# A change to a kernel

A Trainium2 kernel in Tile. Each change is traced through the code before it is run; then its result is given, and at the end why.

## The inputs

From the reference program:

~~~python
D_MODEL = 1024
BATCH = 1
SEQ = 256
DEPTH = 2
GRID_W = 64
CTX_LEN = 256
N_MIXERS = 3
RMS_EPS = 1e-6
ADA_CHUNKS = 6
D_RNN = D_MODEL
RG_BLOCK_W = 256
RG_BLOCKS = D_RNN // RG_BLOCK_W
CONV_WIDTH = 4
CONV_PAD = (2, 1)
LRU_C = 8.0
NA_HEAD_DIM = 64
NA_HEADS = D_MODEL // NA_HEAD_DIM
NA_ROWS_MAX = 8
NA_COLS = 16
FT_GROUPS = 4
FT_GROUP_W = D_MODEL // FT_GROUPS
D_FF = 7 * D_MODEL // 2
N_EXPERTS = 8
TOP_K = 2
kernel_name = "hybrid_rglru_natten_fnet_moe_dit"
_drawn_inputs = setup_inputs
def setup_inputs(seed: int = 0) -> dict:
    key = jax.random.key(seed)
    ks = jax.random.split(key, 32)
    (n_a, n_b, n_c), n_dense, n_moe = _layer_counts(DEPTH)
    d = D_MODEL
    def nrm(k, shape, s):
        return jax.random.normal(k, shape, jnp.float32) * s
    u = jax.random.uniform(ks[11], (n_a, 2, D_RNN), jnp.float32, 0.9, 0.999)
    a0 = u ** (1.0 / LRU_C)
    rg_lambda = jnp.log(a0) - jnp.log1p(-a0)
    return {
        "x": nrm(ks[0], (BATCH, SEQ, d), 1.0),
        "c": nrm(ks[1], (BATCH, d), 1.0),
        "ctx": nrm(ks[2], (BATCH, CTX_LEN, d), 1.0),
        "c_ctx": nrm(ks[3], (d,), 1.0),
        "ada_w": nrm(ks[4], (DEPTH, d, ADA_CHUNKS * d), 0.5 * d ** -0.5),
        "ada_b": nrm(ks[5], (DEPTH, ADA_CHUNKS * d), 0.02),
        "norm_g": 1.0 + nrm(ks[6], (DEPTH, 2, d), 0.1),
        "rg_w_in": nrm(ks[7], (n_a, d, 2 * D_RNN), d ** -0.5),
        "rg_conv_w": nrm(ks[8], (n_a, CONV_WIDTH, D_RNN), CONV_WIDTH ** -0.5),
        "rg_conv_b": nrm(ks[9], (n_a, D_RNN), 0.02),
        "rg_wa": nrm(ks[10], (n_a, 2, RG_BLOCKS, RG_BLOCK_W, RG_BLOCK_W), RG_BLOCK_W ** -0.5),
        "rg_ba": nrm(ks[12], (n_a, 2, D_RNN), 0.02),
        "rg_wi": nrm(ks[13], (n_a, 2, RG_BLOCKS, RG_BLOCK_W, RG_BLOCK_W), RG_BLOCK_W ** -0.5),
        "rg_bi": nrm(ks[14], (n_a, 2, D_RNN), 0.02),
        "rg_lambda": rg_lambda,
        "rg_w_out": nrm(ks[15], (n_a, D_RNN, d), D_RNN ** -0.5),
        "na_w_qkv": nrm(ks[16], (n_b, d, 3 * d), d ** -0.5),
        "na_q_g": 1.0 + nrm(ks[17], (n_b, NA_HEAD_DIM), 0.1),
        "na_k_g": 1.0 + nrm(ks[18], (n_b, NA_HEAD_DIM), 0.1),
        "na_rpb": nrm(ks[19], (n_b, NA_HEADS, 2 * NA_ROWS_MAX - 1, 2 * NA_COLS - 1), 0.1),
        "na_w_o": nrm(ks[20], (n_b, d, d), d ** -0.5),
        "ft_w_out": nrm(ks[21], (n_c, d, d), d ** -0.5),
        "ffn_w_gu": nrm(ks[22], (n_dense, d, 2 * D_FF), d ** -0.5),
        "ffn_w_down": nrm(ks[23], (n_dense, D_FF, d), D_FF ** -0.5),
        "moe_router": nrm(ks[24], (n_moe, d, N_EXPERTS), d ** -0.5),
        "moe_w_gu": nrm(ks[25], (n_moe, N_EXPERTS, d, 2 * D_FF), d ** -0.5),
        "moe_w_down": nrm(ks[26], (n_moe, N_EXPERTS, D_FF, d), D_FF ** -0.5),
    }
def setup_inputs(seed=0):
    import zlib
    import numpy as np
    out = dict(_drawn_inputs(seed))
    spreads = {}
    factors = {'rg_ba': 8.0, 'rg_bi': 8.0, 'na_q_g': 8.0, 'na_k_g': 8.0, 'na_rpb': 28.758}
    for name, (base, spread) in spreads.items():
        noise = np.random.default_rng([zlib.crc32(name.encode()), seed]).standard_normal(out[name].shape)
        drawn = base * np.exp(spread * noise) if base else spread * noise
        out[name] = jnp.asarray(drawn.astype(out[name].dtype))
    for name, factor in factors.items():
        out[name] = (out[name] * factor).astype(out[name].dtype)
    return out
~~~

## The kernel

This version passes the check below. Parts that the changes do not touch are left out, as marked.

~~~python
from contextlib import ExitStack
from functools import partial
import numpy as np
import concourse.bass as bass
import concourse.tile as tile
from concourse import bacc as _bacc
from concourse import mybir
from concourse.bass import ds
from concourse.bass_utils import run_bass_kernel_spmd
F32 = mybir.dt.float32
F32R = mybir.dt.float32r
I32 = mybir.dt.int32
AF = mybir.ActivationFunctionType
OP = mybir.AluOpType
AX = mybir.AxisListType
PSUM = bass.MemoryType.PSUM
P = 128
D = 1024
KT = D // P
T = 256
NT = 2 * T
FF = 3584
FT = FF // P
NE = 8
HEADS = 16
EPS = 1e-6
BIG = 4096.0
C_ADAB, C_G, C_CW, C_CB, C_BA, C_BI, C_LAM, C_QG, C_KG, C_EPS = 0, 96, 128, 160, 168, 184, 200, 216, 217, 218
C_SEL2, C_SEL8 = 219, 223
C_LT = 231
C_SLOT = C_LT + 64
NCOL = C_SLOT + 4
MIXER = (
    "gz.0. conv.5. gz.1. ada.0. in.6. in.7. ada.1. conv.1. gelu.0. conv.2. gelu.1. conv.0. ada.2. "
    "conv.4. decay.0. conv.6. gate.0. gate.2. conv.7. gate.1. sig.0. gate.3. coef.0. sig.2. ada.3. ada.4. "
    "w.0.pd coef.2. one.2. conv.3. sig.1. ada.5. sig.3. ada.6. one.0. coef.1. gz.2. sqrt.2. ada.7. x.0. sqrt.0. "
    "scan.0.d coef.3. gz.3. x.2. gate.4. one.3. gate.6. gate.5. gelu.2. w.5.ap one.1. sqrt.3. sqrt.1. gelu.3. "
    "gate.7. ada.8. gz.4. scan.3.d gz.5. sig.5. sig.4. scan.2.d sig.6. sig.7. coef.5. gate.8. "
    "scan.1.d coef.6. gate.9. gated.0.add coef.7. gate.10. gate.11. gated.1.ppd x.1. coef.4. one.5. gelu.5. one.7. gelu.4. "
    "ada.9. one.4. sqrt.5. one.6. sqrt.6. scan.5.d sqrt.7. scan.7.p scan.6.d sqrt.4. sig.9. sig.10. sig.8. "
    "scan.4.d sig.11. coef.11. coef.10. ada.10. gated.2.ppd gated.3.apd ada.11. coef.9. one.10. one.11. coef.8. one.9. "
    "sqrt.10. sqrt.11. gate.12. one.8. gate.14. sqrt.9. sqrt.8. gate.13. gate.15. scan.11.d sig.15. sig.12. w.8.pd sig.14. "
    "scan.9.p sig.13. scan.8.p scan.10.p coef.12. gated.5.pdd gated.4.ppd w.9.ad gz.6. coef.14. mod.1. gz.7. coef.13. "
    "one.14. one.12. coef.15. po.0. one.13. gelu.6. x.5. one.15. sqrt.12. sqrt.13. po.1. sqrt.14. scan.12.d po.2. scan.14.d "
    "mod.0. po.3. sqrt.15. po.4. w.10.ad scan.13.p po.5. gelu.7. scan.15.p x.7. gated.6.adp gated.7.adp x.4. x.6. po.6. "
    "w.1.pd po.7. x.3.")
# ... lines 47 to 53 stand in the diff
def ADAS(i):
    return (i > 0) + (i == 27)
class Cut:
    def __init__(self, parts):
        self.parts = parts
    def __getitem__(self, at):
        o = at[1].start or 0
        return self.parts[o // 512][:, o % 512:at[1].stop - o // 512 * 512]
class Weights:
    def __init__(self, nc, raw, hi, plan, q, split):
        self.nc, self.raw, self.hi, self.plan, self.q, self.split = nc, list(raw), hi, plan, q, split
        self.i = self.dma = self.spl = 0
        self.t, self.whole = {}, []
        self.spare = [self.raw.pop(0)]
        self.end = self.fine = len(plan)
    def _dma(self):
        while self.raw and self.dma < self.end:
            key, src, width, split = self.plan[self.dma]
            pool = self.raw.pop(0)
            r = pool.tile([P, 2048], F32, name="raw", tag="w")
            if self.dma:
                self.q.dma_start(r[:, :width], src)
            else:
                self.first_halves = [(r[:, h:h + width // 2], src[:, h:h + width // 2]) for h in (0, width // 2)]
            self.t[self.dma] = [r, None, None, pool]
            self.dma += 1
# ... lines 80 to 83 left out
    def _split(self, n):
        self._dma()
        while self.spl < min(n, self.dma):
            key, src, width, split = self.plan[self.spl]
            if split:
                t = self.t[self.spl]
                if split == "cut":
                    t[1], t[2] = (Cut([self.part("w", F32R) for _ in range(4)]) for _ in range(2))
                    for j in range(0, 2048, 512):
                        s = slice(j, j + 512)
                        self.nc.scalar.activation(t[1][:, s], t[0][:, s], AF.Copy)
                        self.nc.vector.tensor_tensor(t[2][:, s], t[0][:, s], t[1][:, s].bitcast(F32), op=OP.subtract)
                    self.raw.append(t[3])
# ... lines 97 to 103 left out
    def in_two(self, how=None, lazy=False):
# ... lines 105 to 108 left out
        hi = self.hi.tile([P, 2048], F32R, name="whi", tag="w")
        pool = self.spare.pop(0)
        lo = pool.tile([P, 2048], F32R, name="wlo", tag="w")
        pieces = 2 if self.spl >= self.fine else 1
        cuts = [slice(i * width // pieces, (i + 1) * width // pieces) for i in range(pieces)]
        def high(part=None):
            for s in cuts if part is None else cuts[part:part + 1]:
                if how and how[0] == "p":
                    self.nc.gpsimd.tensor_scalar(hi[:, s], t[0][:, s], 1.0, 0.0, op0=OP.mult, op1=OP.add)
                else:
                    self.nc.scalar.activation(hi[:, s], t[0][:, s], AF.Copy)
        eng = self.nc.gpsimd if split == "pool" or how and how[1] == "p" else self.nc.vector
        def rest(part=None):
            for s in cuts if part is None else cuts[part:part + 1]:
                eng.tensor_tensor(lo[:, s], t[0][:, s], hi[:, s].bitcast(F32), op=OP.subtract)
            if part == 0:
                return
            self.spare.append(t[3])
            t[1:] = hi, lo, pool
# ... lines 128 to 143 left out
    def get(self, key, hold=False):
# ... lines 145 to 156 left out
        r, hi, lo, pool = self.t.pop(i)
        w = self.plan[i][2]
        if self.plan[i][3] == "cut":
            return hi, lo
        if self.plan[i][3]:
            self.raw.append(pool)
            return hi[:, :w], lo[:, :w]
# ... lines 164 to 167 left out
class Tiles:
# ... lines 169 to 171 left out
        self.t, self.held = {}, []
# ... lines 173 to 179 left out
    def get(self, key):
        assert self.plan[self.i][0] == key and self.i < self.dma, (self.i, self.dma)
        r, pool = self.t.pop(self.i)
        self.held.append(pool)
# ... lines 184 to 187 left out
        self.held = []
        self.load()
def build(tc, a, out):
    nc = tc.nc
    MIXER_STEPS = []
    for step in MIXER.split():
        what, n, how = step.split(".")
        MIXER_STEPS.append((what, int(n), how))
    with tc.tile_pool(name="k", bufs=1) as kp, \
            tc.tile_pool(name="hi", bufs=2) as hip, \
            tc.tile_pool(name="sm", bufs=4) as sp, tc.tile_pool(name="xp", bufs=4) as xp, tc.tile_pool(name="xq", bufs=1) as xq, tc.tile_pool(name="ps", bufs=8, space=PSUM) as pp, ExitStack() as steady, ExitStack() as stack:
        wp = [steady.enter_context(tc.tile_pool(name=f"w{i}", bufs=1)) for i in range(NW)]
        up = stack.enter_context(tc.tile_pool(name="u", bufs=NU))
        def X(name, dt=F32):
# ... lines 202 to 204 left out
        def X8(name, k, pool=xq, dt=F32):
            if k < 4:
                return X(name, dt)
# ... lines 208 to 210 left out
            t[1] -= 1
            if not t[1]:
                del eights[name]
            return t[0][:, (k - 4) * 512:(k - 3) * 512]
        def U(name, dt=F32):
            nonlocal up
            t = up.tile([P, 512], dt, name=name, tag="u")
            return t
        def PS(name):
            t = pp.tile([P, 512], F32, name=name, tag="p")
            return t
        def small(name, shape, dt=F32):
            t = sp.tile(shape, dt, name=name)
            return t
        act, tt, stt, ts = nc.scalar.activation, nc.vector.tensor_tensor, nc.vector.scalar_tensor_tensor, nc.vector.tensor_scalar
        mm = nc.tensor.matmul
        def mm3(ps, wl, wr, first, last):
            (lh, ll), (rh, rl) = wl, wr
            mm(ps, lhsT=lh, rhs=rh, start=first, stop=False)
            mm(ps, lhsT=lh, rhs=rl, start=False, stop=False)
            mm(ps, lhsT=ll, rhs=rh, start=False, stop=last)
        def pool_copy(out, x):
            return nc.gpsimd.tensor_scalar(out, x, 1.0, 0.0, op0=OP.mult, op1=OP.add)
        def split_lo(lo, x, hi):
            tt(lo, x, hi.bitcast(F32), op=OP.subtract)
        cols = kp.tile([P, NCOL], F32, name="cols")
# ... lines 237 to 243 stand in the diff
        zp = [kp.tile([P, 2, T + 4], F32, name=f"zp{i}", tag=f"s{i}") for i in range(2)]
        def col(i, n=1):
            return cols[:, i:i + n]
        plan = []
        def add(key, src, width=2048, split=True):
            plan.append((key, src, width, split))
        for q in range(4):
            add("xz", a["w_xz"][q], 1536)
        for what, n, how in MIXER_STEPS:
            if what == "in" and n == 6:
                add("xz", a["w_xzb"])
            elif what == "ada":
                add("ada0c", a["ada0c"][n], split=False)
            elif what == "gate" and n % 4 == 0:
                add(what, a["w_gate"][n // 4], split=False)
            elif what == "gz" and n % 2 == 0:
                add(what, a["w_gz"][n // 2])
        for i in range(4):
            add("wout", a["w_out"][i])
        order = []
        for q in range(4):
            for i in range(7):
                order.append(("up", 7 * q + i))
                if i == 0 and q:
                    order.append(("down", q - 1))
        order.append(("down", 3))
        left = list(range(28))
        for what, i in order:
            if what == "up":
# ... lines 273 to 276 left out
                for _ in range(ADAS(i)):
# ... lines 278 to 295 left out
        W.part, W.after = U, M
# ... lines 297 to 299 left out
        for k in range(KT):
            t = X8("x", k)
            nc.sync.dma_start(t, a["xT"][:, k])
            x.append(t)
# ... lines 304 to 309 left out
        for k in range(KT):
            adas.append([U("ada") for _ in range(4)])
# ... lines 312 to 322 left out
        nc.vector.memset(cz, 0.0)
        def warm(n):
            ps = PS("warm")
            for _ in range(n):
                mm(ps[:, :P], lhsT=zp[0][:, 0, :P], rhs=zp[0][:, 1, :P], start=True, stop=True)
        warm(32)
        adab = col(C_ADAB, 96).rearrange("p (l c f) -> p l c f", l=2, c=6)
        def ada_dve(raw, l, c, f, vs):
            for v in vs:
                acc = small("acc", [P, 1])
                scr = U("scr")
                nc.vector.tensor_tensor_reduce(scr, raw[:, :512], scb[:, v, :512], 1.0, adab[:, l, c, f:f + 1],
                                               op0=OP.mult, op1=OP.add, accum_out=acc)
                scr = U("scr")
                nc.vector.tensor_tensor_reduce(scr, raw[:, 512:], scb[:, v, 512:], 1.0, acc,
                                               op0=OP.mult, op1=OP.add, accum_out=mod[:, l, c, f, v:v + 1])
        def set_A(n, f0, f1, vs=slice(0, 2)):
# ... lines 340 to 342 left out
            stt(A[:, n, f0:f1, vs], mod[:, l, 3 * i + 1, f0:f1, vs], 1.0, g, op0=OP.add, op1=OP.mult)
        class Norm:
# ... lines 345 to 348 left out
            def _cut(self, xk, vs):
                if len(vs) == 2:
                    return [(slice(0, NT), xk)]
                v = vs[0]
                return [(HALF[v], xk if xk.shape[-1] == T else xk[:, HALF[v]])]
            def add(self, k, xk, vs=None):
                vs = vs or self.vs
                sq = self.sum if k == 0 and self.sum is not None else U("sq")
                for h, xv in self._cut(xk, vs):
                    act(sq[:, h], xv, AF.Square)
                t = slice(vs[0] * T, (vs[-1] + 1) * T)
# ... lines 360 to 363 left out
            def finish(self, s=None, vs=None):
                self.factors(s, vs)
                if s is None:
                    self.turned(vs)
            def factors(self, s=None, vs=None):
                vs = vs or self.vs
                self.s = s = s if s is not None else self.s if self.s is not None else small("std", [P, 4])
                ps = PS("ss")
                b = slice(2 * vs[0], 2 * vs[-1] + 2)
                for i in range(b.start, b.stop):
                    mm(ps[:, i:i + 1], lhsT=self.sum[:, i * P:(i + 1) * P], rhs=ones[:, 0:1], start=True, stop=True)
                act(s[:, b], ps[:, b], AF.Sqrt, scale=1.0 / D, bias=col(C_EPS))
                nc.vector.reciprocal(s[:, b], s[:, b])
            def turned(self, vs=None):
                vs = vs or self.vs
                self.r = self.r if self.r is not None else PS("rstd")
                for i in range(2 * vs[0], 2 * vs[-1] + 2):
                    nc.tensor.transpose(self.r[:, i * P:(i + 1) * P], self.s[:, i:i + 1].to_broadcast([P, P]), ident)
            def start(self, k, xk, vs=None):
                if k not in self.h:
                    self.h[k] = U("hhi", F32R), U("hlo", F32R)
                hi, xr = self.h[k][0], U("xr")
                vs = vs or self.vs
                for v in vs:
                    h = HALF[v]
                    xv = xk[v] if isinstance(xk, tuple) else xk[:, h]
                    stt(xr[:, h], xv, A[:, self.n, k, v:v + 1], self.r[:, h], op0=OP.mult, op1=OP.mult)
                    act(hi[:, h], xr[:, h], AF.Identity, bias=mod[:, self.l, 3 * self.i, k, v:v + 1])
                return k, xr, vs
            def end(self, started):
                k, xr, vs = started
                hi, lo = self.h[k]
                for v in vs:
                    h = HALF[v]
                    stt(lo[:, h], xr[:, h], mod[:, self.l, 3 * self.i, k, v:v + 1], hi[:, h].bitcast(F32), op0=OP.add, op1=OP.subtract)
        HALF = [slice(0, T), slice(T, NT)]
        def boundary(w2, hk, nk, done, nrm, xs, key):
            wn = []
            def old(v, m, ks):
                if ks[0] == 0:
                    po[v, m] = PS("po")
# ... lines 405 to 415 left out
            act(small("std", [P, 4])[:, 0:1], col(C_EPS), AF.Sqrt)
            done(6, po.pop((0, 0)), 0)
            done(7, po.pop((0, 1)), 0)
# ... lines 419 to 424 left out
            pn = [[PS("pn") for _ in range(2)] for _ in range(2)]
            wn = [W.get(key), W.get(key)]
            started = [nrm.start(k, xs[k], (0,)) for k in range(2)]
            for v in range(2):
                for k in range(KT):
# ... lines 430 to 432 left out
                    if k + 2 < KT:
                        started.append(nrm.start(k + 2, xs[k + 2], (v,)))
                    if v == 0:
                        if k == 1:
                            done(6, po.pop((1, 0)), 1)
                        if k == 2:
                            done(7, po.pop((1, 1)), 1)
# ... lines 440 to 443 left out
                        if k >= KT - 2:
                            started.append(nrm.start(k - KT + 2, xs[k - KT + 2], (1,)))
# ... lines 446 to 448 left out
        LAT = slice(T, NT)
        nrm = Norm(0)
        for k in range(KT):
            nrm.add(k, x[k])
            if k == 2:
                act(cz[:, :, 0:2], cT, AF.Silu)
        nrm.factors()
        def ada_first(k):
            ps = PS("ada")
            for i in range(KT):
                j = i % 4
                mm(ps[32 * j:32 * j + 32, :256], lhsT=cz[:, i], rhs=adas[k][i // 2][:, i % 2 * 256:i % 2 * 256 + 256], start=i < 4, stop=i > 3,
                   tile_position=(0, 32 * j), skip_group_check=True)
            adas[k] = None
            s = U("adas")
            act(s[:, :256], ps[:, :256], AF.Copy)
            return s
        def ada_summed(k, s):
            pm = PS("pm")
            for c in range(2):
                mm(pm[:, 2 * c:2 * c + 2], lhsT=s[:, P * c:P * c + P], rhs=col(C_SEL2, 2), start=True, stop=True)
            tt(mod[:, 0, 0:2, k], pm[:, :4].rearrange("p (c v) -> p c v", c=2), adab[:, 0, 0:2, k].unsqueeze(2).to_broadcast([P, 2, 2]), op=OP.add)
# ... lines 471 to 476 left out
        warm(3)
        s = ada_first(0)
        high(1)
        nrm.turned()
        warm(1)
        ada_summed(0, s)
        warm(2)
        pz = [PS("pz") for _ in range(6)]
        for k in range(KT):
            st = nrm.start(k, x[k])
            nrm.end(st)
            if k == 0:
                rest(1)
            if k % 2 == 0:
                wz = W.get("xz")
            o = k % 2 * 768
            for f in range(6):
                if f == 0 and k < 7:
                    s = ada_first(k + 1)
                if f == 1 and k < 7:
                    ada_summed(k + 1, s)
                if f == 3 and k in (1, 3, 5):
                    W._split(W.i + 1)
                mm3(pz[f], [w[:, o + f * P:o + f * P + P] for w in wz], h0[k], k == 0, k == 7)
        W.fine = len(plan)
        qg8 = kp.tile([P, 1], F32, name="qg8")
# ... lines 503 to 509 stand in the diff
        W.split = 0
        def two_parts(name, src, how):
            hi = U(name + "hi", F32R)
            lo = U(name + "lo", F32R)
            if how[0] == "p":
                pool_copy(hi, src)
            else:
                act(hi, src, AF.Copy)
            (nc.gpsimd if how[1] == "p" else nc.vector).tensor_tensor(lo, src, hi.bitcast(F32), op=OP.subtract)
            return hi, lo
        def do_w(n, how):
            W.split_next(how)
        def do_in(f, how):
            if f == 6:
                wz[f] = wz[f + 1] = W.get("xz")
            t = PS("pz")
            for k in range(KT):
                o = k * 256 + f % 2 * P
                mm3(t, [w[:, o:o + P] for w in wz[f]], h0[k], k == 0, k == KT - 1)
            pz.append(t)
            del wz[f]
        def do_decay(n, how):
            lam = col(C_LAM, 16)
            y0, y1, y2 = (small(f"sp{i}", [P, 16]) for i in range(3))
            act(y0, lam, AF.Abs)
# ... lines 535 to 540 left out
            for n in (15, 13, 11, 9, 7, 5, 3):
                stt(y2, y2, 1.0 / n, y1, op0=OP.add, op1=OP.mult)
            stt(y2, y2, 1.0, y0, op0=OP.add, op1=OP.mult)
            ts(y1, lam, -1.0, 0.0, op0=OP.mult, op1=OP.max)
            stt(y2, y2, 2.0, y1, op0=OP.mult, op1=OP.add)
            ts(c4, y2, 4.0, None, op0=OP.mult)
            ts(cm8, y2, -8.0, None, op0=OP.mult)
        def do_conv(f, how):
# ... lines 549 to 554 left out
            for j in range(1, 4):
                stt(tv, b[:, :, j:j + T], col(C_CW + j * KT + f), tv, op0=OP.mult, op1=OP.add)
            z[f] = t
        def do_gz(f, how):
            if f % 2 == 0:
                wz[f] = wz[f + 1] = W.get("gz")
            ps = PS("pgz")
# ... lines 562 to 566 left out
        def do_gelu(f, how):
            t = U("gl")
            act(t, gl[f], AF.Gelu_apprx_tanh)
            gl[f] = t
        def do_gate(i, how):
# ... lines 572 to 575 left out
            for g in range(2):
                ps = PS("pg")
                for k in range(2):
                    mm(ps, lhsT=wg[n][0][:, d, g, k, m * P:(m + 1) * P], rhs=z[2 * n + k], start=k == 0, stop=k == 1)
                ri[i, g] = ps
            if i % 4 == 3:
                W.raw.append(wg.pop(n)[1])
                W._dma()
        def do_sig(i, how):
            n, d, m = i // 4, i // 2 % 2, i % 2
            for g in range(2):
                t = U("ri")
                act(t, ri[i, g], AF.Sigmoid, bias=col((C_BI if g else C_BA) + d * KT + 2 * n + m))
                ri[i, g] = t
        def do_coef(i, how):
# ... lines 591 to 593 left out
            t = U("th")
            c = d * KT + 2 * n + m
            act(t, e, AF.Tanh, scale=c4[:, c:c + 1])
            act(e, e, AF.Exp, scale=cm8[:, c:c + 1])
            ri[i, 2] = t
        def do_one(i, how):
            e, t = ri[i, 0], ri[i, 2]
            stt(t, e, 1.0, t, op0=OP.add, op1=OP.mult)
            stt(e, t, 2.0, t, op0=OP.subtract, op1=OP.mult)
# ... lines 603 to 606 left out
        def do_scan(i, how):
# ... lines 608 to 614 left out
            else:
                a0, a1 = slice(T - 1, None, -1), slice(NT - 1, T - 1, -1)
# ... lines 617 to 632 left out
        def do_ada(i, how):
            g, k, n = i // 8, i % 8, 4 if i > 7 else 8
            if k == 0:
                ada_ps[g] = PS("ada")
            ps = ada_ps[g]
            raw = W.get("ada0c")
            for j in range(4):
                mm(ps[32 * j:32 * j + 32, :], lhsT=cz[:, 2 * k + j // 2 if g else k], rhs=raw[:, 512 * j:512 * j + 512],
                   start=k == 0, stop=k == n - 1, tile_position=(0, 32 * j), skip_group_check=True)
            if k == n - 1:
                ada_ps[g] = U("adas")
                act(ada_ps[g], ps, AF.Copy)
        def do_mod(g, how):
            s = ada_ps.pop(g)
            pm = PS("pm")
            nc_ = 1 if g else 2
            for i in range(4):
                l = s[:, P * i:P * i + P]
                if g:
                    for j in range(2):
                        mm(pm[:, 4 * i:4 * i + 4], lhsT=l, rhs=col(C_SEL8 + 4 * j, 4), start=j == 0, stop=j == 1)
                else:
                    mm(pm[:, 8 * i:8 * i + 8], lhsT=l, rhs=col(C_SEL8, 8), start=True, stop=True)
            pv = pm[:, :16 * nc_].rearrange("p (i c h v) -> p c h i v", i=4, c=nc_, h=2)
            for c in range(nc_):
                for h in range(2):
                    tt(mod[:, 0, 2 + 2 * g + c, 4 * h:4 * h + 4], pv[:, c, h],
                       adab[:, 0, 2 + 2 * g + c, 4 * h:4 * h + 4].unsqueeze(2).to_broadcast([P, 4, 2]), op=OP.add)
        def do_po(k, how):
            for j in range(NPO):
                if k == 0:
                    wz["po", j] = W.get("wout")
                for m in range(2):
                    if k == 0:
                        po[2 * j + m] = PS("po")
                    o = k * 256 + m * P
                    mm3(po[2 * j + m], [w[:, o:o + P] for w in wz["po", j]], ys[k], k == 0, k == KT - 1)
        steps = dict(w=do_w, decay=do_decay, conv=do_conv, gz=do_gz, gelu=do_gelu, gate=do_gate, sig=do_sig, coef=do_coef,
                     one=do_one, sqrt=do_sqrt, scan=do_scan, gated=do_gated, x=do_x, ada=do_ada, mod=do_mod, po=do_po)
        steps["in"] = do_in
        needs = {"sqrt": ["one"], "scan": ["sqrt"], "coef": ["sig", "decay"], "one": ["coef"], "gelu": ["gz"], "sig": ["gate"]}
        done = set()
        for what, n, how in MIXER_STEPS:
            for w in needs.get(what, []):
                assert (w, 0 if w == "decay" else n) in done
            if what in ("po", "ada") and n % 8:
                assert (what, n - 1) in done
            if what == "mod":
                assert ("ada", 4 * n + 7) in done
            if what == "gated":
                assert ("gelu", n) in done
                for d in range(2):
                    assert ("scan", 4 * (n // 2) + 2 * d + n % 2) in done
            done.add((what, n))
            steps[what](n, how)
        scb = kp.tile([P, 2, D], F32, name="scb", tag="scb")
# ... lines 689 to 693 left out
        def residual(xk, ps, l, c, k, vs=(0, 1)):
            for v in vs:
                h = slice(v * T, (v + 1) * T)
                stt(xk[:, h], ps[:, h], mod[:, l, c, k, v:v + 1], xk[:, h], op0=OP.mult, op1=OP.add)
# ... lines 698 to 701 left out
        for d in range(6):
            if d // 2 < NPO:
                ps = po.pop(d)
            else:
# ... lines 706 to 708 left out
                ps = PS("po")
# ... lines 710 to 726 left out
        xl = None
        def down_done(d, ps, v):
            h = HALF[v]
            stt(xl[:, d] if v else x[d][:, h], ps[:, h], mod[:, 0, 5, d, v:v + 1], x[d][:, h], op0=OP.mult, op1=OP.add)
            nrm.add(d, xl[:, d] if v else x[d][:, h], (v,))
        for what, i in order:
            if what == "up":
                if i < 2:
                    pg, pu = pp2[i]
                else:
                    w2 = W.get("up")
                    pg, pu = PS("pg"), PS("pu")
# ... lines 739 to 741 left out
                sg = U("sg")
                act(sg, pg, AF.Silu)
                tt(sg, sg, pu, op=OP.mult)
                hi = U("fhi", F32R)
                lo = U("flo", F32R)
                act(hi, sg, AF.Copy)
                split_lo(lo, sg, hi)
                hf[i] = hi, lo
                for _ in range(ADAS(i)):
# ... lines 751 to 756 left out
                    if l and c == 4 and f == 6:
                        set_A(3, 0, KT, slice(1, 2))
            else:
                if i == 3:
                    nrm = Norm(2)
                    xl = kp.tile([P, KT, T], F32, name="xl", tag="scb")
                for j in range(4):
# ... lines 764 to 767 left out
                    for m in range(2):
                        d = 2 * j + m
                        ps = PS("pd")
# ... lines 771 to 785 left out
        pk = boundary(W.get("down"), [hf[21 + k] for k in range(7)], 7, down_done, nrm,
                      [(x[k][:, :T], xl[:, k]) for k in range(KT)], "wk")
# ... lines 788 to 793 left out
        for name in ("selS", "selB"):
            for i in range(2):
                raw = U(name)
                nc.gpsimd.dma_start(raw, a[name][:, i])
                sels.append(U(name, F32R))
# ... lines 799 to 801 left out
        def parts(x, n):
            hi, lo = U("sqhi", F32R), U("sqlo", F32R)
            act(hi[:, :n], x[:, :n], AF.Copy)
            nc.gpsimd.tensor_tensor(lo[:, :n], x[:, :n], hi[:, :n].bitcast(F32), op=OP.subtract)
            return hi, lo
        def head_sums(f, x, ps, n):
            sq = U("sq")
            act(sq[:, :n], x, AF.Square)
            two = parts(sq, n)
            def rest():
                for i in range(2):
                    mm(ps[:, :n], lhsT=sel(0, f), rhs=two[i][:, :n], start=f + i == 0, stop=f + i == KT)
            late.append(rest)
        def factors(ps, n):
            r = U("std")
            act(r[:, :n], ps[:, :n], AF.Sqrt, scale=1.0 / 64, bias=col(C_EPS))
            nc.vector.reciprocal(r[:, :n], r[:, :n])
            return parts(r, n)
        def normalize(f, x, g, two, n):
            ps = PS("pb")
            for i in range(2):
                mm(ps[:, :n], lhsT=sel(1, f), rhs=two[i][:, :n], start=i == 0, stop=i == 1)
            stt(x, x, g, ps[:, :n], op0=OP.mult, op1=OP.mult)
        kraw, qraw = [], []
        pss = PS("ssk")
        for f in range(KT):
            if f > 3:
                if f % 2 == 0:
                    w2 = W.get("wk")
                pk.append(PS("pk"))
# ... lines 832 to 834 left out
                if f > 4:
                    for _ in range(2 if f < 7 else 1):
# ... lines 837 to 840 left out
            kraw.append(t)
        del pk
        psq = PS("ssq")
        for f in range(KT):
            if f % 2 == 0:
                w2 = W.get("wq")
                t = U("qraw")
            ps = PS("pq")
# ... lines 849 to 851 left out
            for _ in range(2 if f == 0 else 1):
# ... lines 853 to 860 left out
            qraw.append(x)
# ... lines 862 to 873 left out
        biases, scores, probs, pts, vs, os_ = {}, {}, {}, {}, [[None] * 2 for _ in range(4)], {}
        def operands(h):
            biases[h] = U("bias")
            nc.sync.dma_start(biases[h], a["bias"][h])
        def score(h):
# ... lines 879 to 881 left out
            for i in (h, h + 1):
                scores[i] = [(PS("ps"), U("pt"), small("st", [P, 8])) for _ in range(2)]
            for qt in range(2):
                for e in range(2):
                    r = slice(64 * e, 64 * e + 64)
                    mm(scores[h + e][qt][0], lhsT=qraw[p][r, qt * P:(qt + 1) * P], rhs=kraw[p][r], start=True, stop=True,
                       tile_position=(64 * e, 0))
            kraw[p] = qraw[p] = None
            if h == 14:
                W.raw.append(xq)
                W._dma()
        def maxima(h):
            bias = biases.pop(h)
            for qt, (ps, pt, st) in enumerate(scores[h]):
                nc.vector.tensor_reduce(st[:, 0:1], ps[:, :T], axis=AX.X, op=OP.max)
# ... lines 897 to 902 left out
        def normed(h):
            probs[h] = []
            for ps, pt, st in scores.pop(h):
                nc.vector.reciprocal(st[:, 4:5], st[:, 3:4])
                probs[h].append((pt, st))
# ... lines 908 to 910 left out
        def turned(h):
            pr = probs.pop(h)
            ps = [PS("ptt") for _ in range(2)]
# ... lines 914 to 918 left out
        def turned_copy(h):
            for j in range(2):
                t = U("ptc")
# ... lines 922 to 924 left out
        def values(h):
# ... lines 926 to 929 left out
            po = PS("po")
            for t in range(4):
                for e in range(2):
                    c = p % 4 * P + 64 * e
                    mm(po[64 * e:64 * e + 64, :T], lhsT=vs[t][p // 4][:, c:c + 64], rhs=pt[e][t // 2][:, t % 2 * T:(t % 2 + 1) * T],
                       start=t == 0, stop=t == 3, tile_position=(0, 64 * e), skip_group_check=True)
# ... lines 936 to 944 left out
        def step(i):
            for f, d in STEPS:
                if 0 <= i + d < HEADS and (early is False or d > 2):
# ... lines 948 to 951 left out
        for c in range(2):
            pv = [PS("pv") for _ in range(4)]
            for kh in range(2):
# ... lines 955 to 964 left out
                if c == 0 and kh == 0:
                    cb = kp.tile([P, NE], F32, name="cb")
                    pb = PS("pb")
                    for k in range(KT):
                        mm(pb[:, :NE], lhsT=mod[:, 1, 3, k, 1:2].to_broadcast([P, P]), rhs=rt[:, k], start=k == 0, stop=k == KT - 1)
                    nc.vector.tensor_copy(cb, pb[:, :NE])
                if c == 0 and kh == 1:
                    for i in range(-6, -4 + LEAD):
                        step(i)
            for t in range(4):
                vs[t][c] = U("v")
# ... lines 976 to 981 left out
        with tc.manual_schedule():
            for i in range(-4 + LEAD, HEADS + 3):
# ... lines 984 to 986 left out
        up = stack.enter_context(tc.tile_pool(name="m", bufs=NM, reuse_waits="tile"))
        M.free += [stack.enter_context(tc.tile_pool(name=f"m{i}", bufs=1, reuse_waits="tile")) for i in range(NR)]
# ... lines 989 to 992 left out
        exact = U("exact", F32R)
# ... lines 994 to 996 left out
        ht = [[kp.tile([P, 512], F32, name="ht", tag=f"s{2 * q + h}") for h in range(2)] for q in range(2)]
        nrm = Norm(3, (1,))
        pl = [PS("pl") for _ in range(2)]
        def project(d, w2):
            ps = PS("po")
# ... lines 1002 to 1005 left out
            stt(xl[:, d], ps[:, :T], mod[:, 1, 2, d, 1:2], xl[:, d], op0=OP.mult, op1=OP.add)
            t = U("xa")
            ts(t[:, :T], xl[:, d], A[:, 3, d, 1:2], None, op0=OP.mult)
            rest()
            nrm.add(d, xl[:, d])
            return t
        def logits(d, t):
            for q in range(2):
                mm(pl[q][:, :NE], lhsT=t[:, q * P:(q + 1) * P], rhs=rt[:, d], start=d == 0, stop=d == KT - 1)
        def turn_tokens(d, t):
            ps = PS("pht")
            for q in range(2):
                nc.tensor.transpose(ps[:, q * P:(q + 1) * P], t[:, q * P:(q + 1) * P], ident)
            for q in range(2):
                act(ht[q][d // 4][:, (d % 4) * P:(d % 4 + 1) * P], ps[:, q * P:(q + 1) * P], AF.Copy)
        rs = kp.tile([P, 4], F32, name="rs")
        xa = {}
        for d in range(KT):
            if d % 2 == 0:
                w2 = W.get("wo")
            xa[d] = project(d, w2)
            if d:
                logits(d - 1, xa[d - 1])
            if 0 < d <= KT - 3:
                turn_tokens(d - 1, xa.pop(d - 1))
            if d == KT - 3:
                act(rs[:, 0:1], col(C_EPS), AF.Sqrt)
        M.free += W.raw + W.spare + [hip] * 2 + [lent]
        M.load()
        nrm.finish(rs)
        logits(KT - 1, xa[KT - 1])
# ... lines 1037 to 1050 stand in the diff
        lo_ = lg.unsqueeze(2).to_broadcast([P, 2, NE, NE])
        tt(wk2, lo_, le, op=OP.is_equal)
        tt(wk, lo_, le, op=OP.is_gt)
        tt(wk2, wk2, a_lt(cols, NE).unsqueeze(1).to_broadcast([P, 2, NE, NE]), op=OP.mult)
        tt(wk, wk, wk2, op=OP.add)
        nc.vector.tensor_reduce(rank, wk, axis=AX.X, op=OP.add)
        rank = rank.rearrange("p q e -> p (q e)")
        ts(sel, rank, 2.0, None, op0=OP.is_lt)
        ps = PS("pp")
        mm(ps[:, :NE], lhsT=trir, rhs=sel[:, :NE], start=True, stop=True)
        mm(ps[:, NE:2 * NE], lhsT=trir, rhs=sel[:, NE:], start=True, stop=False)
        mm(ps[:, NE:2 * NE], lhsT=onesr, rhs=sel[:, :NE], start=False, stop=True)
        posf = pos.rearrange("p q e -> p (q e)")
        ts(posf, rank, 2.0, BIG, op0=OP.is_ge, op1=OP.mult)
        nc.vector.tensor_reduce(mx, lg, axis=AX.X, op=OP.max)
        tt(gates, lg, mx.unsqueeze(2).to_broadcast([P, 2, NE]), op=OP.subtract)
        act(gates, gates, AF.Exp)
        act(rs[:, 0:1], col(C_EPS), AF.Silu)
        tt(posf, posf, ps[:, :2 * NE], op=OP.add)
        pc = PS("pc")
        mm(pc[:, :NE], lhsT=onesr, rhs=sel[:, :NE], start=True, stop=False)
        mm(pc[:, :NE], lhsT=onesr, rhs=sel[:, NE:], start=False, stop=True)
        ng = kp.tile([P, NE], F32, name="ng")
        ngi = kp.tile([P, NE], I32, name="ngi")
        ts(ng, pc[:, :NE], float(G), None, op0=OP.is_gt)
        for g in range(2, NG):
            stt(ng, pc[:, :NE], float(g * G), ng, op0=OP.is_gt, op1=OP.add)
        nc.vector.tensor_copy(ngi, ng)
        mosti = kp.tile([P, 1], I32, name="mosti")
        def gates_and_most():
            most = small("most", [P, 1])
            nc.vector.tensor_reduce(most, pc[:, :NE], axis=AX.X, op=OP.max)
            nc.vector.tensor_copy(mosti, most)
            tt(gates, gates, sel.bitcast(F32).rearrange("p (q e) -> p q e", q=2), op=OP.mult)
            nc.vector.tensor_reduce(mx, gates, axis=AX.X, op=OP.add)
            nc.vector.reciprocal(mx, mx)
            tt(gates, gates, mx.unsqueeze(2).to_broadcast([P, 2, NE]), op=OP.mult)
        def onehots(pos_e):
            oh = U("oh")
# ... lines 1090 to 1092 left out
        def gather(oh, h):
            ps = PS("pgx")
            for k in range(4):
                for q in range(2):
                    mm(ps[:, k * P:(k + 1) * P], lhsT=ht[q][h][:, k * P:(k + 1) * P],
                       rhs=oh[:, q * P:(q + 1) * P], start=q == 0, stop=q == 1)
            xg = X("xg")
            for k in range(4):
                o, b = slice(k * P, (k + 1) * P), mod[:, 1, 3, 4 * h + k, 1:2]
# ... lines 1102 to 1106 left out
        def way_back(pos_e, gate_e):
            ps = PS("pw")
            for i, v in enumerate((pos_e, gate_e)):
                for q in range(2):
                    nc.tensor.transpose(ps[:, i * T + q * P:i * T + (q + 1) * P], v[:, q:q + 1].to_broadcast([P, P]), ident)
            oht = otp.tile([P, NG * T], F32R, name="oht")
            gs = small("gs", [P, NG])
            scr = U("scr")
            for g in range(NG):
# ... lines 1116 to 1120 left out
        def up_jobs(ps, xg, w, c, i, g):
            n = 512 if c < 3 else T
            for k in (i,) if c < 3 else (2 * i, 2 * i + 1):
                for q in range(4):
                    o = 0 if c < 3 else (k % 2) * D
                    mm(ps[g][G * q:G * (q + 1), :n], lhsT=xg[k // 4][:, (k % 4) * P + g * G:(k % 4) * P + (g + 1) * G],
                       rhs=w[:, o + q * n:o + (q + 1) * n], start=k == 0, stop=k == KT - 1, tile_position=(0, G * q),
                       skip_group_check=True)
        def down_jobs(ps, w, i, g):
            for j in range(2):
                for h in range(2):
                    q = 2 * h + j
                    mm(ps[g][G * q:G * (q + 1)], lhsT=mt[:, (g * FT + 2 * i + j) * G:(g * FT + 2 * i + j + 1) * G],
                       rhs=w[:, j * D + h * 512:j * D + (h + 1) * 512], start=i == 0, stop=i == FT // 2 - 1,
                       tile_position=(0, G * q), skip_group_check=True)
        def groups(n, job):
            def more(g):
                if n is None:
# ... lines 1139 to 1142 left out
            def rest(g):
                job(g)
                if g + 1 < NG:
                    more(g + 1)
            more(1)
        def banks(name):
            ps = [PS(name) for _ in range(NG)]
            for g in range(1, NG):
                nc.vector.memset(ps[g], 0.0)
            return ps
        def hidden(ps, c):
            s = []
            n = T if c < 3 else P
            for g in range(NG):
                if g % 2 == 0:
                    s2 = U("ms")
                o = s2[:, g % 2 * T:g % 2 * T + n]
                act(o, ps[g][:, :n], AF.Silu)
                tt(o, o, ps[g][:, n:2 * n], op=OP.mult)
                s.append(o)
            return s
        def turn(s, c):
            n = 2 if c < 3 else 1
            for g2 in range(2):
                ps = PS("pt")
                for g in (2 * g2, 2 * g2 + 1):
                    for b in range(n):
                        nc.tensor.transpose(ps[:, g % 2 * T + b * P:g % 2 * T + (b + 1) * P], s[g][:, b * P:(b + 1) * P], ident)
                o = mt.rearrange("p (g t) -> p g t", g=NG)[:, 2 * g2:2 * g2 + 2, c * T:c * T + n * P]
                i = ps.rearrange("p (g t) -> p g t", g=2)[:, :, :n * P]
                if g2:
                    act(o, i, AF.Copy)
                else:
                    nc.vector.tensor_copy(o, i)
        def combine(py, back):
            ps = [PS("pc") for _ in range(4)]
            for g in range(NG):
                hi, lo = U("yhi", F32R), U("ylo", F32R)
                act(hi, py[g], AF.Copy, scale=back[1][:, g:g + 1])
                stt(lo, py[g], back[1][:, g:g + 1], hi.bitcast(F32), op0=OP.mult, op1=OP.subtract)
                for m in range(4):
                    for v in (hi, lo):
                        for h in range(2):
                            r = slice(64 * h, 64 * (h + 1))
                            mm(ps[2 * h + m // 2][:, m % 2 * T:(m % 2 + 1) * T], lhsT=v[r, m * P:(m + 1) * P],
                               rhs=back[0][r, g * T:(g + 1) * T], start=g == 0 and m % 2 == 0 and v is hi,
                               stop=g == NG - 1 and v is lo, tile_position=(64 * h, 0), skip_group_check=True)
            for b in range(4):
                for m in range(2):
                    k = 2 * b + m
                    stt(xl[:, k], ps[b][:, m * T:(m + 1) * T], mod[:, 1, 5, k, 1:2], xl[:, k], op0=OP.mult, op1=OP.add)
        mt = mtp.tile([P, NG * FT * G], F32, name="mt")
        def expert(tiles, xg, n, between):
            s = None
            def pieces(c, sizes, key, job):
                i = 0
                for size in sizes:
                    ws = []
                    for _ in range(size):
                        ws.append((i, tiles.get(key)))
                        job(*ws[-1], 0)
                        if i == 2 and s:
                            turn(s, c - 1)
                        between(c, i)
                        i += 1
                    groups(n, lambda g: [job(*w, g) for w in ws])
                    tiles.release()
            for c, sizes in enumerate(UP_PIECES):
                ps = banks("pu")
                pieces(c, sizes, "mup", lambda i, w, g: up_jobs(ps, xg, w, c, i, g))
                s = hidden(ps, c)
            py = banks("py")
            pieces(4, DOWN_PIECES, "mdown", lambda i, w, g: down_jobs(py, w, i, g))
            return py
        xg = [gather(onehots(pos[:, :, 0]), 0), None]
        xg[1] = gather(onehots(pos[:, :, 0]), 1)
        gates_and_most()
        done = None
        for e in range(NE):
            n = nc.tensor.value_load(ngi[0:1, e:e + 1], min_val=0, max_val=NG - 1)
            back, xg2, oh = [], [], []
            def between(c, i):
                nonlocal done
                if (c, i) == (0, 4) and done:
                    combine(*done)
                    done = None
                if (c, i) == (1, 4):
                    back.extend(way_back(pos[:, :, e], gates[:, :, e]))
                if e + 1 < NE and (c, i) == (4, 4):
                    oh.append(onehots(pos[:, :, e + 1]))
                if e + 1 < NE and c == 4 and i in (8, 10):
                    xg2.append(gather(oh[0], i // 2 - 4))
            done = expert(M, xg, n, between), back
            xg = xg2
        combine(*done)
        for k in range(KT):
            nc.sync.dma_start(out[:, k], xl[:, k])
        assert W.i == len(plan) and M.i == len(plan2)
        done = None
        n_most = nc.values_load(mosti[0:1, 0:1], min_val=0, max_val=T)
        with tc.If(n_most > P):
            with tc.For_i(0, NE, 1) as e:
                pe, ge = small("sp0", [P, 2]), small("sp1", [P, 2])
                nc.vector.tensor_copy(pe, pos[:, :, ds(e, 1)].rearrange("p q o -> p (q o)"))
                nc.vector.tensor_copy(ge, gates[:, :, ds(e, 1)].rearrange("p q o -> p (q o)"))
                ts(pe, pe, -float(P), None, op0=OP.add)
                sub = []
                add_expert(lambda *v: sub.append(v), a["m_up"], a["m_down"], ds(e, 1))
                V = Tiles(nc, M.free, sub, nc.sync)
                V.load()
                oh = onehots(pe)
                xg = [gather(oh, h) for h in range(2)]
                back = way_back(pe, ge)
                combine(expert(V, xg, None, lambda c, i: None), back)
            for k in range(KT):
                nc.sync.dma_start(out[:, k], xl[:, k])
def a_lt(cols, n):
    return cols[:, C_LT:C_LT + n * n].rearrange("p (e o) -> p e o", e=n)
def add_expert(add, up, down, e):
    for i in range(28):
        add("mup", up[e, i].rearrange("o p n -> (o p) n"))
    for i in range(14):
        add("mdown", down[e, i].rearrange("o p n -> (o p) n"))
SHAPES = {
    "xT": (P, KT, NT), "cT": (P, KT, 2), "c2": (2, D), "cols": (P, NCOL), "cst": (P, 4, P), "router": (P, KT, NE),
    "selS": (P, 2, 512), "selB": (P, 2, 512), "bias": (HEADS, P, 2 * T),
# ... lines 1269 to 1293 left out
def _layout(x, c, ctx, c_ctx, ada_w, ada_b, norm_g, rg_w_in, rg_conv_w, rg_conv_b, rg_wa, rg_ba, rg_wi, rg_bi, rg_lambda,
# ... lines 1295 to 1307 left out
    o["cols"] = np.concatenate([
        _cols(ada_b), _cols(norm_g.reshape(4, D)), _cols(rg_conv_w[0]), _cols(rg_conv_b), _cols(rg_ba[0]), _cols(rg_bi[0]),
        _cols(rg_lambda[0]), np.tile(na_q_g[0], 2)[:, None], np.tile(na_k_g[0], 2)[:, None], np.full((P, 1), EPS, f),
        sel2, sel8, lt, (np.arange(P) % G).astype(f)[:, None] + G * np.arange(NG, dtype=f)[None]], 1)
# ... lines 1312 to 1320 left out
    w0 = ada_w[0].reshape(D, 6, D)
# ... lines 1322 to 1365 left out
~~~

## The check

Each version is built for the chip and then run in the instruction-level simulator with its race detector on. The run must end, and the outputs must be finite and agree with the reference within bounds. A version can fail by a data race, a semaphore race, a deadlock, NaN or inf, wrong values, a read of memory that it has not written, or a refusal by the build. The simulator fills memory that was never written with NaN and refuses most reads of bytes that still belong to an earlier tile. Tile gives a tile its slot at its first write; tiles of one tag take their slots in the order in which the code first writes them, while other ready work may be reordered; a deadlock over slots is found when the kernel is built. The race detector takes semaphore waits and drains, with what follows from them, as order. Queue order serves between TensorE's matmuls and transposes, except in the row-tile case below; on another engine it does not order a compute instruction's write after an earlier compute instruction's read, whatever the distance. It also counts as data races, when nothing orders them, two engines on one PSUM bank and 32-partition quadrant, reads included; two matmuls from different row tiles of one tiling mode into one bank and quadrant; and two Pool instructions in which different Q7 cores both read or both write the same 16 partitions, the cores being counted from each operand's start partition. A wait on an engine's compute instruction covers its earlier compute instructions. Most reads of SBUF or PSUM bytes last written under another tensor's name are refused, padding included.

## Change 1, to the kernel above

~~~diff
--- before.py
+++ after.py
@@ -47,7 +47,7 @@
 NPO = 1
 STEPS = [('operands', 4), ('score', 3), ('maxima', 3), ('exps', 2), ('turned', 1), ('values', 0), ('values_split', -1),
          ('normed', 2), ('turned_copy', 1), ('scaled', 2)]
-NW, NU, NM, NR, LEAD = 7, 45, 8, 7, 3
+NW, NU, NM, NR, LEAD = 7, 45, 7, 8, 3
 UP_PIECES, DOWN_PIECES = ((4, 4), (8,), (8,), (4,)), (5, 5, 4)
 G = 32
 NG = P // G
@@ -237,7 +237,7 @@
         cst = kp.tile([P, 4, P], F32, name="cst")
         ones, ident, tri, iota = (cst[:, i] for i in range(4))
         cT = kp.tile([P, KT, 2], F32, name="cT")
-        cz = kp.tile([P, KT, 32], F32, name="cz")
+        cz = kp.tile([P, KT, 32], F32, name="cz", tag="cz")
         mod = kp.tile([P, 2, 6, KT, 2], F32, name="mod")
         A = kp.tile([P, 4, KT, 2], F32, name="A")
         rt = kp.tile([P, KT, NE], F32, name="rt")
@@ -503,7 +503,7 @@
         ts(qg8, col(C_QG), 0.125, None, op0=OP.mult)
         W.split = 2
         del x
-        c4 = kp.tile([P, 16], F32, name="c4")
+        c4 = kp.tile([P, 16], F32, name="c4", tag="c4")
         cm8 = kp.tile([P, 16], F32, name="cm8")
         z, gl, ys, wg, wz, ri, ada_ps, po = {}, {}, {}, {}, {}, {}, {}, {}
         x = {}
@@ -1037,14 +1037,14 @@
         for d in sorted(xa):
             turn_tokens(d, xa.pop(d))
         del os_
-        lg = kp.tile([P, 2, NE], F32, name="lg")
+        lg = kp.tile([P, 2, NE], F32, name="lg", tag="c4")
         for q in range(2):
             stt(lg[:, q], pl[q][:, :NE], rs[:, 2 + q:3 + q], cb, op0=OP.mult, op1=OP.add)
         gates = kp.tile([P, 2, NE], F32, name="gates")
         pos = kp.tile([P, 2, NE], F32, name="pos")
         sel = kp.tile([P, 2 * NE], F32R, name="sel")
         mx = small("mx", [P, 2])
-        rank = small("rank", [P, 2, NE])
+        rank = kp.tile([P, KT, 32], F32, name="rank", tag="cz")[:, 0, :2 * NE].rearrange("p (q e) -> p q e", q=2)
         wk = U("wk")[:, :2 * NE * NE].rearrange("p (q e o) -> p q e o", q=2, e=NE)
         wk2 = U("wk2")[:, :2 * NE * NE].rearrange("p (q e o) -> p q e o", q=2, e=NE)
         le = lg.unsqueeze(3).to_broadcast([P, 2, NE, NE])
~~~

### Trace

1. The diff, hunk by hunk.
   - Hunk 1: `NM` goes from 8 to 7 (slots of pool "m", tag "u") and `NR` from 7 to 8 (one-slot pools `m0`..`m7`, handed to `M.free`).
   - Hunk 2: `cz`, [P, 8, 32] F32, gets tag "cz" in `kp`.
   - Hunk 3: `c4`, [P, 16] F32, gets tag "c4".
   - Hunk 4: `lg`, [P, 2, 8], takes tag "c4". `rank` moves from `sp` into a second "cz" tile and is a view of its first 16 columns.

2. Lifetime of `cz`. The pool `kp` has `bufs=1`, so the new tile gets the slot only after every access to the old one is released. The writers are `nc.vector.memset(cz, 0.0)` and the Silu into `cz[:, :, 0:2]`. The readers are `ada_first` (k=0..7, `lhsT=cz[:, i]`) and `do_ada`. In `do_ada`, step 0 reads `cz[:, 0]`, step 7 reads `cz[:, 7]`, and step 11 (g=1, k=3) reads `cz[:, 6]` and `cz[:, 7]`. Does a read follow the first write of `rank`? The last printed one is `ada.11` in MIXER, far before the router. Later modulation goes through `scb` in `ada_dve`. No cycle is seen.

3. Lifetime of `c4`. It is written by `ts(c4, y2, 4.0, ...)` in `do_decay` and read by `act(t, e, AF.Tanh, scale=c4[:, c:c + 1])` in `do_coef`. The last coef in MIXER is `coef.15`. The new `lg` is first written by the `stt` after `nrm.finish(rs)`, so all sixteen reads precede it. DVE then writes what ACT read; Tile's release carries that cross-engine wait. Both are 64 bytes per partition. `cm8` keeps its own tag.

4. Are bytes read under a stale name? `lg[:, 0]` and `lg[:, 1]` are both written before `le` or `lo_` is consumed, so 16 of 16 columns are fresh. For `rank`, `tensor_reduce(rank, wk, axis=AX.X)` writes [P, 2, 8] from [P, 2, 8, 8]; that is columns 0..15 of the 256. The readers, `ts(sel, rank, 2.0, ...)` and `ts(posf, rank, 2.0, BIG, ...)`, touch those 16 only. The other 240 columns are never read through the new tile, so the old `cz` bytes stay hidden.

5. Is the view legal? `[:, 0, :2 * NE]` is [P, 16] at step 1. Splitting it gives q step 8, e step 1, and the later `rank.rearrange("p q e -> p (q e)")` merges back to step 1, count 16. The partition dimension is untouched and the view is F32 in SBUF, used on VectorE. Closed.

6. `NM`=7: can the U tiles run out? Printed holders around `project(7)`: `exact`, the running sum of `nrm`, `xa[5]`, `xa[6]`, the new `xa[7]`, and one `sq`. `turn_tokens` pops `xa[0]` to `xa[4]` at d=1..5, so three `xa` remain. That is 6 of 7. Lines 1002 to 1005 are left out.

7. Later peaks. In routing, `exact`, `wk`, `wk2` and perhaps the norm sum make 4, as the three `xa` tiles are turned before. In the experts, `hidden` makes two "ms" tiles (g=0, 2), turned at i=2 of the next chunk. At chunk 4 the turn at i=2 precedes `oh` at i=4, so the count is at most 3. `way_back` at (1, 4) takes one `scr`. `combine` at (0, 4) takes `yhi` and `ylo` per g, each group consumed by its own matmuls; two groups overlapping make 4. No printed holder waits for a later U tile.

8. `NR`=8: `M.free` gains a pool. `Tiles.get` asserts `self.i < self.dma`, and an extra buffer only lets loads run further ahead. Pieces hold at most 8 tiles, as before. The assertion on `M.i == len(plan2)` counts plan entries, not pools.

9. Space. Seven U slots save 2 KiB; if a streamed tile is 2048 F32 wide, `m7` adds 8 KiB. `lg` saves 64 bytes and `rank` four `sp` slots of 64 bytes. These pools open after the 90 KiB "u" pool (45 × 2 KiB) is evidently left, but the openings of `mtp` and `otp` and the tile of `X` are in left-out lines. The total cannot be formed; a refusal stays possible but unshown.

10. Weighing. Both tag reuses are ordered by release and read only fresh bytes, and the U count closes at 6 of 7. The riskiest new access is the write of `rank` over `cz`; the end of `do_ada` before the router closes it. The forecast is a pass, with space as the residue.

Verdict before the run: it passes the check (chance of passing: 73 in 100).

### Result

The version deadlocked.

~~~text
DeadlockException: Deadlock detected!
Tile ylo_8726 (needed by I-8728, InstTensorScalarPtr from kernel.py::1182) is waiting for a slot of tag 'u' of pool 'm' (bufs=7); all of that tag's slots are held by yhi_8665, yhi_8685, yhi_8705, yhi_8725, ylo_8666, ylo_8686, ylo_8706.
Tile pc_8664 (needed by I-8678, InstMatmult from kernel.py::1187) is waiting for a slot of tag 'p' of pool 'ps' (bufs=8); all of that tag's slots are held by pc_8661, pc_8662, pc_8663, pu_8575, pu_8576, pu_8577, pu_8578, py_8262.
Tile raw_8816 (needed by I-8817, InstDMACopy from kernel.py::177) is waiting for a slot of tag 'w' of pool 'w0' (bufs=1); all of that tag's slots are held by raw_8360.
If the tiles on a line above must be live at the same time, raise bufs= for their tag or give some of them another tag.
  line 1363, in kernel: r = run_bass_kernel_spmd(program(), [arrays], core_ids=[0])
  line 1353, in program: with tile.TileContext(nc) as tc:
~~~

## Trying a fix

`NM` = 7 set this off. At `between(0, 4)`, the four `pu` and four old `py` banks fill all eight PSUM slots. Group 0's matmuls write all four `pc` tiles, so they cannot finish until `py[3]` is released. Its release needs the `stt` into `ylo_8726`. By then four `yhi` and three `ylo` hold all seven slots, and group 0's pair awaits I-8678, the first write of `pc_8664`. Eight slots were needed; step 7 counted four. The `w0` line is likely a consequence. A repair must release `py[3]` with at most seven U tiles. Evacuating the last group into one scaled F32 tile does this: six plus one is seven, and its split can wait for group 0's pair. Raising `NM` would undo the change and add 2 KiB.

~~~diff
--- before.py
+++ after.py
@@ -1179,6 +1179,12 @@
             for g in range(NG):
                 hi, lo = U("yhi", F32R), U("ylo", F32R)
-                act(hi, py[g], AF.Copy, scale=back[1][:, g:g + 1])
-                stt(lo, py[g], back[1][:, g:g + 1], hi.bitcast(F32), op0=OP.mult, op1=OP.subtract)
+                if g == NG - 1:
+                    y = U("y")
+                    act(y, py[g], AF.Copy, scale=back[1][:, g:g + 1])
+                    act(hi, y, AF.Copy)
+                    split_lo(lo, y, hi)
+                else:
+                    act(hi, py[g], AF.Copy, scale=back[1][:, g:g + 1])
+                    stt(lo, py[g], back[1][:, g:g + 1], hi.bitcast(F32), op0=OP.mult, op1=OP.subtract)
                 for m in range(4):
                     for v in (hi, lo):
~~~

Three pairs and `y` fit in seven slots. The read into `y` releases `py[3]`, `pc_8664` gets its bank, and group 0's matmuls release two slots for the last `hi` and `lo`. The product is rounded to F32 before the same split, so values should agree closely. Pool sizes stay as in the failing version, which reached the experts in scheduling. A later slot conflict hidden so far remains the main risk. Chance of passing: 82 in 100.

The patched version passed the check.

The run confirms that seven slots suffice once the last group leaves PSUM through `y`; the patched version was not run on a chip. The patch cures the fault for the check and keeps the change whole. It gives up the last split's independence from group 0's matmuls and adds a ScalarE copy. All three calls of `combine` share the repair. "Raising `NM` would undo the change" is too wide: that would undo one value of it.

## Why change 1 failed

The rule that decides the case is that a slot is granted at a tile's first write and freed only after its last access. The check's description gives the first half; the message shows the second in the tiles that it lists as still holding their slots. A cycle can therefore run through two pools at once, one in SBUF and one in PSUM. Before the change `NM` was 8, so the four pairs fitted exactly and every `py` bank could be released before any group's matmuls had finished.

On a chip. The build stops while the instructions are being ordered, so no program exists and nothing reaches a chip.

The trace in hindsight. Step 7 went wrong: "`combine` at (0, 4) takes `yhi` and `ylo` per g, each group consumed by its own matmuls; two groups overlapping make 4." It assumed that a group's matmuls could always finish, without asking where their PSUM banks come from. The step's last sentence, "No printed holder waits for a later U tile", is false for the same reason.

The printed code answers that question. `pp` has `bufs=8`; `banks("pu")` and `banks("py")` take four each; and `combine` is called after chunk 0's matmuls have begun, with the previous expert's `py` still unread.

The closing claim of step 10, "the U count closes at 6 of 7", covers only the projection peak of step 6. The tag reuses of steps 2 to 5 are not named in the message, and they passed unchanged in the patched version. The space question of step 9 did not decide the first result, and the patched version, with the same pool sizes, was not refused.

To carry over. When a change lowers the slot count of a pool or adds live tiles to it, count the tiles that must be live at once, and for each consumer expected to free them check whether a slot that the consumer itself needs, in any pool, waits on a tile still queued for the first pool.
